# A change to a kernel

A Trainium2 kernel in Tile. Each change is traced through the code before it is run; then its result is given, and at the end why.

## The inputs

From the reference program:

~~~python
D_MODEL = 1024
BATCH = 1
SEQ = 1024
DEPTH = 2
CHUNK = 64
N_LEFT_CHUNKS = 8
BAND = (N_LEFT_CHUNKS + 1) * CHUNK
HEAD_DIM = 64
N_HEADS_A = 8
N_HEADS_B = 8
A_W = N_HEADS_A * HEAD_DIM
B_W = N_HEADS_B * HEAD_DIM
MIX_W = A_W + B_W
REL_CLIP = 256
Q_BLOCK = 128
LRU_WIDTH = D_MODEL
LRU_BLOCKS = 4
LRU_BLOCK_W = LRU_WIDTH // LRU_BLOCKS
CONV_WIDTH = 4
LRU_C = 8.0
D_FF = -(-(8 * D_MODEL) // (3 * 256)) * 256
RMS_EPS = 1e-6
N_ATTN_LAYERS = (DEPTH + 1) // 2
N_REC_LAYERS = DEPTH // 2
kernel_name = "hybrid_chunked_sb_rglru_trunk"
_drawn_inputs = setup_inputs
def setup_inputs(seed: int = 0) -> dict:
    key = jax.random.key(seed)
    ks = jax.random.split(key, 24)
    f32 = jnp.float32
    def nrm(k, shape, fan_in):
        return jax.random.normal(k, shape, f32) * (fan_in ** -0.5)
    def gain(k, shape):
        return 1.0 + 0.05 * jax.random.normal(k, shape, f32)
    u = jax.random.uniform(ks[12], (N_REC_LAYERS, LRU_WIDTH), f32, 0.9, 0.999)
    base = u ** (1.0 / LRU_C)
    lam = jnp.log(base) - jnp.log1p(-base)
    return {
        'x': jax.random.normal(ks[0], (BATCH, SEQ, D_MODEL), f32),
        'attn_w_in': nrm(ks[1], (N_ATTN_LAYERS, D_MODEL, 3 * MIX_W), D_MODEL),
        'attn_rel_bias': 0.2 * jax.random.normal(ks[2], (N_ATTN_LAYERS, N_HEADS_A, 2 * REL_CLIP + 1), f32),
        'attn_w_out': nrm(ks[3], (N_ATTN_LAYERS, MIX_W, D_MODEL), MIX_W),
        'rg_w_in': nrm(ks[4], (N_REC_LAYERS, D_MODEL, 2 * LRU_WIDTH), D_MODEL),
        'rg_conv_w': nrm(ks[5], (N_REC_LAYERS, CONV_WIDTH, 1, LRU_WIDTH), CONV_WIDTH),
        'rg_conv_b': 0.01 * jax.random.normal(ks[6], (N_REC_LAYERS, LRU_WIDTH), f32),
        'rg_w_a': nrm(ks[7], (N_REC_LAYERS, LRU_BLOCKS, LRU_BLOCK_W, LRU_BLOCK_W), LRU_BLOCK_W),
        'rg_b_a': 0.01 * jax.random.normal(ks[8], (N_REC_LAYERS, LRU_BLOCKS, LRU_BLOCK_W), f32),
        'rg_w_i': nrm(ks[9], (N_REC_LAYERS, LRU_BLOCKS, LRU_BLOCK_W, LRU_BLOCK_W), LRU_BLOCK_W),
        'rg_b_i': 0.01 * jax.random.normal(ks[10], (N_REC_LAYERS, LRU_BLOCKS, LRU_BLOCK_W), f32),
        'rg_lambda': lam,
        'rg_w_out': nrm(ks[11], (N_REC_LAYERS, LRU_WIDTH, D_MODEL), LRU_WIDTH),
        'norm_mix_pre': gain(ks[13], (DEPTH, D_MODEL)),
        'norm_mix_post': gain(ks[14], (DEPTH, D_MODEL)),
        'norm_ffn_pre': gain(ks[15], (DEPTH, D_MODEL)),
        'norm_ffn_post': gain(ks[16], (DEPTH, D_MODEL)),
        'ffn_w_gate': nrm(ks[17], (DEPTH, D_MODEL, D_FF), D_MODEL),
        'ffn_w_up': nrm(ks[18], (DEPTH, D_MODEL, D_FF), D_MODEL),
        'ffn_w_down': nrm(ks[19], (DEPTH, D_FF, D_MODEL), D_FF),
    }
def setup_inputs(seed=0):
    import zlib
    import numpy as np
    out = dict(_drawn_inputs(seed))
    spreads = {}
    factors = {'rg_b_a': 50.485, 'rg_b_i': 28.122}
    for name, (base, spread) in spreads.items():
        noise = np.random.default_rng([zlib.crc32(name.encode()), seed]).standard_normal(out[name].shape)
        drawn = base * np.exp(spread * noise) if base else spread * noise
        out[name] = __import__('jax').numpy.asarray(drawn.astype(out[name].dtype))
    for name, factor in factors.items():
        out[name] = (out[name] * factor).astype(out[name].dtype)
    return out
~~~

## The kernel

This version passes the check below. Parts that the changes do not touch are left out, as marked.

~~~python
from contextlib import ExitStack, contextmanager, nullcontext
import concourse.bass as bass
import concourse.tile as tile
from concourse import mybir
from concourse.masks import make_identity
from concourse._compat import with_exitstack
F32 = mybir.dt.float32
F32R = mybir.dt.float32r
BF16 = mybir.dt.bfloat16
AF = mybir.ActivationFunctionType
ALU = mybir.AluOpType
PSUM = bass.MemoryType.PSUM
P = 128
S = 1024
D = 1024
KT = D // P
HALF = 512
NT = S // P
FF = 2816
NF = FF // P
EPS = 1e-6
BIG = 1e30
class HiddenT:
    def __init__(self, trunk, pool):
        self.nc = trunk.nc
        self.half = [tuple(pool.tile([P, KT, HALF], F32R, tag="hT", bufs=4, name=trunk.uid("hT"))
                           for _ in range(2)) for _ in range(2)]
    def take(self, t, pst, scratch, pool):
        nc = self.nc
        tok = slice((t % 4) * P, (t % 4) * P + P)
        hh, hl = (h[:, :, tok] for h in self.half[t // 4])
        for q, ps in enumerate(pst):
            hi = hh[:, 4 * q:4 * q + 4]
            self.last = nc.scalar.copy(hi, ps).ins
            nc.vector.tensor_tensor(hl[:, 4 * q:4 * q + 4], ps, hi.bitcast(F32), op=ALU.subtract)
class HiddenS:
    GROUPS = ((0, 2), (2, 1), (3, 4))
    def __init__(self, trunk, pool):
        self.nc, self.uid = trunk.nc, trunk.uid
        self.g = [[pool.tile([P, n, 4, 512], F32R, tag=f"b{i}{z}", name=trunk.uid("hS"))
                   for z in range(2)] for i, (_, n) in enumerate(self.GROUPS)]
        self.f = {}
    def op(self, i, z, kt):
        for (i0, n), g in zip(self.GROUPS, self.g):
            if i0 <= i < i0 + n:
                return g[z][:, i - i0, kt, :]
    def take(self, t, ps, scratch, pool):
        nc = self.nc
        cols = slice((t % 4) * P, (t % 4) * P + P)
        def new(tag, bufs):
            return pool.tile([P, 2, 4, P], F32, tag=tag, bufs=bufs, name=self.uid(tag))
        def cast(o, x):
            self.last = nc.scalar.copy(o, x).ins
        def sub(o, x, y):
            nc.vector.tensor_tensor(o, x, y, op=ALU.subtract)
        def split(h, l, src):
            cast(h, src)
            sub(l, src, h.bitcast(F32))
        b0, b1, b2 = self.g
        if t < 4:
            f = self.f[t] = new("f", 2)
            for q in range(2):
                split(b0[0][:, q, :, cols], b0[1][:, q, :, cols], ps[q])
                cast(f[:, q], ps[q])
            return
        b12, b22 = ps
        f, e = self.f[t - 4], new("e", 1)
        cast(e[:, 1], b12)
        sub(f[:, 0], b12, f[:, 0])
        split(b1[0][:, 0, :, cols], b1[1][:, 0, :, cols], b22)
        sub(e[:, 1], b22, e[:, 1])
        sub(e[:, 0], b22, f[:, 0])
        sub(f[:, 1], f[:, 1], e[:, 0])
        for src, i in ((e, slice(1, 3)), (f, slice(0, 4, 3))):
            split(b2[0][:, i, :, cols], b2[1][:, i, :, cols], src)
class Trunk:
    def __init__(self, ctx, tc, io):
        self.ctx, self.tc, self.nc, self.io = ctx, tc, tc.nc, io
        nc = self.nc
        self.const = ctx.enter_context(tc.tile_pool(name="const", bufs=1))
        self.main = ctx.enter_context(tc.tile_pool(name="main", bufs=1))
        self.dram = ctx.enter_context(
            tc.tile_pool(name="dram", bufs=1, space=bass.MemoryType.DRAM))
        c = self.const
        self.ident = c.tile([P, P], F32, name="ident")
        make_identity(nc, self.ident)
        self.neghalf = c.tile([P, 1], F32, name="neghalf")
        nc.vector.memset(self.neghalf, -0.5)
        self.zero = c.tile([P, 1], F32, name="zero")
        nc.vector.memset(self.zero, 0.0)
        self.gcol = c.tile([P, 3, KT], F32, name="gcol")
# ... lines 92 to 94 left out
    def pool(self, name, side="left"):
        with self.tc.tile_pool(name=name, bufs=1, side=side, reuse_waits="tile") as p:
            yield p
    def uid(self, s):
        self.n += 1
        return f"{s}{self.n}"
    def split(self, src, a, b, gain=None):
        nc, m = self.nc, self.main
        raw = m.tile([P, 1024], F32, tag="raw", bufs=3, name=self.uid("raw"))
        nc.sync.dma_start(raw.rearrange("p (a b) -> p a b", a=a), src)
        if gain is not None:
            v = raw.rearrange("p (a b) -> p a b", a=a)
            nc.vector.tensor_tensor(v, v, gain.rearrange("p (a o) -> p a o", o=1).to_broadcast([P, a, b]),
                                    op=ALU.mult)
        hi = m.tile([P, 1024], F32R, tag="w", bufs=8, name=self.uid("whi"))
        lo = m.tile([P, 1024], F32R, tag="w", bufs=8, name=self.uid("wlo"))
        nc.scalar.copy(hi, raw)
        nc.vector.tensor_tensor(lo, raw, hi.bitcast(F32), op=ALU.subtract)
        return (hi.rearrange("p (a b) -> p a b", a=a),
                lo.rearrange("p (a b) -> p a b", a=a))
    def proj_T(self, ps, w, cols, hT, half):
        nc = self.nc
        wh, wl = w
        hh, hl = hT.half[half]
        for kt in range(KT):
            nc.tensor.matmul(ps, wh[:, kt, cols], hh[:, kt, :], start=kt == 0, stop=False)
            nc.tensor.matmul(ps, wh[:, kt, cols], hl[:, kt, :], start=False, stop=False)
            nc.tensor.matmul(ps, wl[:, kt, cols], hh[:, kt, :], start=False, stop=kt == KT - 1)
    def rstd(self, pool, parts, junk):
        nc = self.nc
        rs = pool.tile([P, 1], F32, tag="rs", bufs=4, name=self.uid("rs"))
        ss = [pool.tile([P, 1], F32, tag="ss", bufs=4, name=self.uid("ss")) for _ in parts]
        for p, o in zip(parts, ss):
            nc.scalar.activation(junk, p, AF.Square, accum_out=o)
        if len(parts) == 2:
            nc.gpsimd.tensor_tensor(ss[0], ss[0], ss[1], op=ALU.add)
        nc.gpsimd.tensor_scalar(rs, ss[0], 1.0 / D, EPS, op0=ALU.mult, op1=ALU.add)
        nc.gpsimd.tensor_tensor(rs, rs, self.neghalf, op=ALU.pow)
        return rs
    def gain(self, pool, tag, vec, bufs=1):
        g = pool.tile([P, D], F32, tag=tag, bufs=bufs, name=self.uid("g"))
        self.load(g, vec.rearrange("(o d) -> o d", o=1).to_broadcast([P, D]))
        return g
    def load(self, dst, src):
        if self.mark is None:
            return self.nc.sync.dma_start(dst, src)
        with self.tc.issue_after(self.mark):
            return self.nc.sync.dma_start(dst, src)
    def pre_norm(self, pool, x, h, g, sink, t, psum):
        nc = self.nc
        rs = self.rstd(pool, [x], h)
        if g is None:
            nc.scalar.activation(h, x, AF.Copy, scale=rs)
        else:
            nc.vector.scalar_tensor_tensor(h, x, rs, g, op0=ALU.mult, op1=ALU.mult)
        pst = []
        for q in range(2):
            ps = psum()
            for j in range(4):
                kt = 4 * q + j
                nc.tensor.transpose(ps[:, j * P:(j + 1) * P], h[:, kt * P:(kt + 1) * P], self.ident)
            pst.append(ps.rearrange("p (a b) -> p a b", a=4))
        sink.take(t, pst, h, pool)
    def post_norm(self, ms, mg, x_src, x_dst, t, gpost, sink, pool, g=None):
        nc = self.nc
        x = pool.tile([P, D], F32, tag="nx", bufs=2, name=self.uid("x"))
        self.load(x, x_src[t * P:(t + 1) * P, :])
        junk = pool.tile([P, D // len(ms)], BF16, tag="junk", bufs=1, name=self.uid("junk"))
        if mg is ms[0][1]:
            rs = self.rstd(pool, [m for _, m in ms], junk)
        for c, m in ms:
            nc.vector.tensor_tensor(mg[:, c], m, gpost[:, c], op=ALU.mult)
        if mg is not ms[0][1]:
            rs = self.rstd(pool, [m for _, m in ms], junk)
        nc.vector.scalar_tensor_tensor(x, mg, rs, x, op0=ALU.mult, op1=ALU.add)
        nc.sync.dma_start(x_dst[t * P:(t + 1) * P, :], x)
        if sink is not None:
            self.pre_norm(pool, x, mg, g, sink, t, self.psum_t)
    def attention(self, x_src, w_in, bias_t, o_dst, hT):
        nc, tc = self.nc, self.tc
        with ExitStack() as ctx:
            ap = ctx.enter_context(tc.tile_pool(name="att", bufs=1, reuse_waits="tile"))
            prp = ctx.enter_context(tc.tile_pool(name="attproj", bufs=1, space=PSUM, reuse_waits="tile"))
            pp = ctx.enter_context(tc.tile_pool(name="attp", bufs=1, space=PSUM, reuse_waits="tile"))
            def w_cols(c0, n):
                return w_in[:, c0:c0 + n].rearrange("(k p) c -> p k c", p=P)
            vbase = [1024, 1280, 2560, 2816]
            def v_weights(grp):
                wv = w_cols(vbase[grp], 256)
                return [self.split(wv[:, 4 * j:4 * j + 4, :], 4, 256) for j in range(2)]
            def v_tile(grp, w, vt, t2):
                ps = prp.tile([P, 512], F32, tag="proj", bufs=2, name=self.uid("psv"))
# ... lines 187 to 200 left out
            def v_alloc():
                return [ap.tile([P, NT, P], F32, tag="v", bufs=3, name=self.uid("v")) for _ in range(2)]
            def project(p):
                qb, kb = (p * P, 512 + p * P) if p < 4 else (1536 + (p - 4) * P, 2048 + (p - 4) * P)
                st = [[ap.tile([P, S], F32R, tag="st", bufs=12, name=self.uid("st"))
                       for _ in range(3)] for _ in range(2)]
                for which, c0 in ((0, qb), (1, kb)):
                    w = self.split(w_cols(c0, P), KT, P)
                    for half in range(2):
                        ps = prp.tile([P, 512], F32, tag="proj", bufs=2, name=self.uid("psq"))
# ... lines 211 to 227 left out
            def attend(p, st, vt):
                bias = [None, None]
                if p < 4:
                    for h in range(2):
                        b = ap.tile([P, 640], F32, tag="bias", bufs=2, name=self.uid("bias"))
# ... lines 233 to 237 left out
                for i in range(NT):
# ... lines 239 to 241 left out
                    if i % 4 == 0:
                        ops = pp.tile([P, 512], F32, tag="o", bufs=1, name=self.uid("pso"))
# ... lines 244 to 246 left out
                    for h in range(2):
                        qs, k1, k2 = st[h]
                        q = qs[:, i * P:(i + 1) * P]
                        if p < 4 and h == 1:
                            pr = ap.tile([P, 640], F32, tag="nata", bufs=3, name=self.uid("pr"))
                        else:
                            pr = ap.tile([P, 1024], F32, tag="nat", bufs=4, name=self.uid("pr"))
                        if p < 4:
                            mn = [ap.tile([P, 1], F32, tag="mn", bufs=8, name=self.uid("mn")) for _ in range(n_c)]
                            sm = ap.tile([P, 1], F32, tag="sm", bufs=4, name=self.uid("sm"))
                        for c in range(n_c):
                            if p == seq[-1] and h == 1:
                                sc = prp.tile([P, 512], F32, tag="proj", bufs=2, name=self.uid("sc"))[:, :w]
                            else:
                                sc = pp.tile([P, 512], F32, tag="sc", bufs=3, name=self.uid("sc"))[:, :w]
# ... lines 262 to 291 left out
                    for b0 in range(0, len(blocks), 4):
                        bl = blocks[b0:b0 + 4]
                        tr = pp.tile([P, 512], F32, tag="tr", bufs=2, name=self.uid("tr"))
                        pt = ap.tile([P, 512], F32, tag="pt", bufs=3, name=self.uid("pt"))
# ... lines 296 to 309 left out
                    if i % 4 == 3:
                        ob = ap.tile([P, 512], F32, tag="ob", bufs=1, name=self.uid("ob"))
# ... lines 312 to 316 left out
            for t in range(NT):
                x = ap.tile([P, D], F32, tag="st", bufs=12, name=self.uid("x0"))
# ... lines 319 to 323 left out
            for t, x in enumerate(xt):
                h = ap.tile([P, D], F32, tag="st", bufs=12, name=self.uid("h0"))
                with tc.issue_after(hT.last) if t == 1 else nullcontext():
                    self.pre_norm(ap, x, h, g, hT, t,
                                  lambda: pp.tile([P, 512], F32, tag="tr", bufs=2, name=self.uid("pst")))
# ... lines 329 to 341 left out
    def psum(self):
        return self.pp.tile([P, 512], F32, tag="mm", bufs=6, name=self.uid("ps"))
    def psum_t(self):
        return self.pp.tile([P, 512], F32, tag="tr", bufs=2, name=self.uid("pst"))
    def out_product(self, ap, aT, w, x_src, x_dst, gpost_v, g_v, sink, kts):
        nc = self.nc
        wv = [w[kt * P:(kt + 1) * P, :].rearrange("p (a b) -> p a b", a=2) for kt in range(KT)]
        def act(kt, ts, a):
            i = 0
            while i < len(ts):
                n = 1
                while i + n < len(ts) and ts[i + n] == ts[i] + n:
                    n += 1
                nc.sync.dma_start(a[:, i * P:(i + n) * P], aT[kt][:, ts[i] * P:(ts[i] + n) * P])
                i += n
            return a
        def matmuls(ps, passes, first, last):
            for n in range(2):
                for i, (x, y) in enumerate(passes):
                    nc.tensor.matmul(ps[n], x, y[:, n, :], start=first and i == 0,
                                     stop=last and i == len(passes) - 1)
        def norm(t, ps):
            mg = ap.tile([P, D], F32, tag="mg", bufs=2, name=self.uid("mg"))
            ms = [(slice(i * 512, (i + 1) * 512), p) for i, p in enumerate(ps)]
            self.post_norm(ms, mg, x_src, x_dst, t, gpost, sink, ap, g)
        gpost = g = None
        bufs = {"act": 2, "ah": 3, "al": 3}
        for ts in ((0, 1, 4), (2, 3, 5)):
            pst = [[self.psum() for _ in range(2)] for _ in range(3)]
            for kt in kts:
                if g is None and kt == kts[0]:
                    first = self.apool.tile([P, 3, 384], F32, tag="first", name=self.uid("first"))
                    a, ah, al = first[:, 0], first[:, 1].bitcast(F32R), first[:, 2].bitcast(F32R)
                else:
                    a, ah, al = (ap.tile([P, 384], F32 if n == "act" else F32R, tag=n, bufs=bufs[n], name=self.uid(n))
                                 for n in bufs)
                act(kt, ts, a)
                wh, wl = self.split(wv[kt], 2, 512)
                nc.scalar.copy(ah, a)
                nc.vector.tensor_tensor(al, a, ah.bitcast(F32), op=ALU.subtract)
                for t in range(3):
                    tok = slice(t * P, (t + 1) * P)
                    matmuls(pst[t], [(ah[:, tok], wh), (ah[:, tok], wl), (al[:, tok], wh)],
                            kt == kts[0], kt == kts[-1])
            if g is None:
                gpost = self.gain(ap, "gpost", gpost_v)
                g = self.gain(self.apool, "first", g_v)
            for i in ((0, 1, 2) if ts[0] == 0 else (0, 2, 1)):
                norm(ts[i], pst[i])
        rows, acts = [], []
        for i, kt in enumerate(kts):
            raw = self.main.tile([P, 2, 512], F32, tag="w", bufs=8, name=self.uid("raw"))
            nc.sync.dma_start(raw, wv[kt])
            rows.append(raw)
            n = ("ah", "al", "act")[i % 3]
            acts.append(act(kt, (6, 7), ap.tile([P, 384], F32, tag=n, bufs=bufs[n], name=self.uid("act"))[:, :2 * P]))
        for t in range(2):
            ps = [self.psum() for _ in range(2)]
            for i in range(KT):
                matmuls(ps, [(acts[i][:, t * P:(t + 1) * P], rows[i])], i == 0, i == KT - 1)
            norm(6 + t, ps)
    def gate_up(self, ap, hS, wg, wu, gO):
        nc, tt = self.nc, self.nc.vector.tensor_tensor
        n_op = [0]
        def operand(src):
            pool, tag, bufs = (self.main, "w", 8) if n_op[0] % 14 < 8 else (ap, "w2", 6)
            n_op[0] += 1
            t = pool.tile([P, 2, 4, P], F32R, tag=tag, bufs=bufs, name=self.uid("q"))
            self.last = nc.scalar.copy(t[:, 0], src).ins
            tt(t[:, 1], src, t[:, 0].bitcast(F32), op=ALU.subtract)
            return t
        def raw():
            return self.main.tile([P, 2, 4, P], F32, tag="raw", bufs=3, name=self.uid("raw"))
        def rows(w, k, c0, n):
            return w[k * 512:(k + 1) * 512, c0:c0 + n].rearrange("(k p) c -> p k c", p=P)
        def product(a, i):
            ps = self.psum()
            for kt in range(4):
                bh, bl = hS.op(i, 0, kt), hS.op(i, 1, kt)
                nc.tensor.matmul(ps, a[:, 0, kt, :], bh, start=kt == 0, stop=False)
                nc.tensor.matmul(ps, a[:, 0, kt, :], bl, start=False, stop=False)
                nc.tensor.matmul(ps, a[:, 1, kt, :], bh, start=False, stop=kt == 3)
            return ps
        def begin(w, j):
            r = raw()
            for k in range(2):
                nc.sync.dma_start(r[:, k], rows(w, k, j * 256, P))
            a11, a12 = operand(r[:, 0]), operand(r[:, 1])
            return product(a11, 0), product(a12, 1)
        def sums(p1, p2):
            c = [ap.tile([P, 512], F32, tag="c", bufs=11, name=self.uid("c")) for _ in range(4)]
            nc.scalar.copy(c[1], p1)
            tt(c[0], p2, c[1], op=ALU.add)
            return c
        def blocks(w, j, begun=None, after=None):
            a = []
            for k in range(2):
                r = raw().rearrange("p z k c -> p (z k c)").rearrange("p (k c) -> p k c", k=4)
                nc.sync.dma_start(r, rows(w, k, j * 256, 256))
                a.append(r)
            a11, a21 = a[0][:, :, 0:P], a[0][:, :, P:256]
            a12, a22 = a[1][:, :, 0:P], a[1][:, :, P:256]
            with self.tc.issue_after(after) if after else nullcontext():
                if begun is None:
                    begun = [product(operand(a11), 0), None]
                    begun[1] = product(operand(a12), 1)
                q = {}
                q["A22"] = operand(a22)
                tt(a22, a21, a22, op=ALU.add)
                tt(a21, a11, a21, op=ALU.subtract)
                tt(a11, a22, a11, op=ALU.subtract)
                q["S2"] = operand(a11)
                q["S3"] = operand(a21)
                q["S1"] = operand(a22)
                tt(a12, a12, a11, op=ALU.subtract)
                q["S4"] = operand(a12)
            c = sums(*begun) if len(begun) == 2 else begun
            _, u2, u3, c22 = c
            tt(u2, product(q["S2"], 4), u2, op=ALU.add)
            tt(u3, product(q["S3"], 5), u2, op=ALU.add)
            p5 = product(q["S1"], 3)
            tt(u2, p5, u2, op=ALU.add)
            tt(c22, p5, u3, op=ALU.add)
            tt(u2, product(q["S4"], 2), u2, op=ALU.add)
            tt(u3, product(q["A22"], 6), u3, op=ALU.add)
            return c
        begun = {}
        for i in range(4):
            w, j = (wg, wu)[i % 2], i // 2
            begun[i] = begin(w, j)
            if i < 2:
                begun[i] = sums(*begun[i])
        for j in range(NF // 2):
            cg = blocks(wg, j, begun.get(2 * j))
            for o in cg:
                nc.scalar.activation(o, o, AF.Silu)
            cu = blocks(wu, j, begun.get(2 * j + 1), hS.last if j == 0 else None)
            for o, u in zip(cg, cu):
                tt(o, u, o, op=ALU.mult)
            a11, a21, a12, a22 = cg
            s1, s2, s4, _ = cu
            tt(s1, a21, a22, op=ALU.add)
            tt(a21, a11, a21, op=ALU.subtract)
            tt(s2, s1, a11, op=ALU.subtract)
            tt(s4, a12, s2, op=ALU.subtract)
            for name, o in (("A11", a11), ("S2", s2), ("S3", a21), ("S1", s1), ("A22", a22),
                            ("S4", s4), ("A12", a12)):
                nc.sync.dma_start(gO[name][:, j] if name == "A12" else gO[name][j], o)
    def down(self, l, gO, x_src, x_dst, make_sink):
        nc, io = self.nc, self.io
        w = io["ffn_w_down"][l]
        NP = NF // 2
        tt = nc.vector.tensor_tensor
        def block(j, row, c0=0, n=D):
            return w[(2 * j + row) * P:(2 * j + row + 1) * P, c0:c0 + n]
        def split(pool, tag, bufs, src):
            t = pool.tile([P, 2, 512], F32R, tag=tag, bufs=bufs, name=self.uid("o"))
            nc.scalar.copy(t[:, 0], src)
            tt(t[:, 1], src, t[:, 0].bitcast(F32), op=ALU.subtract)
            return t
        def matmuls(ps, a, b, first, last):
            nc.tensor.matmul(ps, a[0], b[:, 0], start=first, stop=False)
            nc.tensor.matmul(ps, a[0], b[:, 1], start=False, stop=False)
            nc.tensor.matmul(ps, a[1], b[:, 0], start=False, stop=last)
        def product(operands, first=0):
            ps = [self.psum() for _ in range(4)]
            js = [*range(first, NP), *range(first)]
            for j in js:
                a, b = operands(j)
                for t in range(4):
                    tok = slice(t * P, (t + 1) * P)
                    matmuls(ps[t], (a[:, 0, tok], a[:, 1, tok]), b, j == js[0], j == js[-1])
            return ps
        main = self.main
        with self.pool(f"d{l}") as ap:
            m1, m2 = ([ap.tile([P, D], F32, tag="m", bufs=8, name=self.uid("m")) for _ in range(4)]
                      for _ in range(2))
            lo, hi = slice(0, 512), slice(512, D)
            with self.pool(f"da{l}", "right") as da:
                ts = [da.tile([P, 3, 512], F32, tag="t", bufs=NP, name=self.uid("t")) for _ in range(NP)]
                n_op = [0]
                def sp(src):
                    n_op[0] += 1
                    return split(*((ap, "wb", 4) if n_op[0] % 3 == 0 else (main, "w", 8)), src)
                def fetch(name, j, src=None):
                    r = main.tile([P, 2, 512], F32, tag="raw", bufs=3, name=self.uid("raw"))
                    self.mark = nc.sync.dma_start(r[:, 0], gO[name][j]).ins
                    if src is not None:
                        nc.sync.dma_start(r[:, 1], src)
                    return r[:, 0], r[:, 1]
                def rest(j):
                    self.load(ts[j][:, 0:2], block(j, 0).rearrange("p (a b) -> p a b", a=2))
                    tt(ts[j][:, 1], ts[j][:, 1], ts[j][:, 0], op=ALU.subtract)
                def p1(j):
                    a, b = fetch("A11", j, block(j, 0, 0, 512) if j < 4 else None)
                    if j >= 4:
                        b = ts[j][:, 0]
                        rest(j)
                    return sp(a), sp(b)
                def p6(j):
                    a, b22 = fetch("S2", j, block(j, 1, 512, 512))
                    tt(ts[j][:, 2], b22, ts[j][:, 1], op=ALU.subtract)
                    if 4 <= j < 8:
                        rest(j - 4)
                    return sp(a), sp(ts[j][:, 2])
                def p7(j):
                    t = ts[j][:, 0]
                    tt(t, ts[j][:, 2], t, op=ALU.subtract)
                    return sp(fetch("S3", j)[0]), sp(t)
                def p5(j):
                    return sp(fetch("S1", j)[0]), sp(ts[j][:, 1])
                def p4(j):
                    a, b21 = fetch("A22", j, block(j, 1, 0, 512))
                    tt(b21, ts[j][:, 2], b21, op=ALU.subtract)
                    return sp(a), sp(b21)
                for m, ps in zip(m1, product(p1)):
                    nc.scalar.copy(m[:, lo], ps)
                for m, ps in zip(m1, product(p6, 4)):
                    tt(m[:, hi], ps, m[:, lo], op=ALU.add)
                gpost = self.gain(ap, "gpost", io["norm_ffn_post"][l])
                for m, n, ps in zip(m1, m2, product(p7)):
                    tt(n[:, lo], ps, m[:, hi], op=ALU.add)
                for m, n, ps in zip(m1, m2, product(p5)):
                    tt(m[:, hi], ps, m[:, hi], op=ALU.add)
                    tt(n[:, hi], ps, n[:, lo], op=ALU.add)
                for n, ps in zip(m2, product(p4)):
                    tt(n[:, lo], n[:, lo], ps, op=ALU.subtract)
            with make_sink() as sink:
                def norm(r, a, m):
                    ms, mg = [(slice(0, D), m)], m
                    if r == 0 and sink is None:
                        ms = [(c, m[:, c]) for c in (hi, lo)]
                        mg = ap.tile([P, D], F32, tag="mg", bufs=1, name=self.uid("mg"))
                    self.post_norm(ms, mg, x_src, x_dst, 4 * r + a, gpost, sink, ap)
                for a in range(4):
                    norm(1, a, m2[a])
                def p3(j):
                    r = main.tile([P, 2, 512], F32, tag="raw", bufs=3, name=self.uid("raw"))
                    nc.sync.dma_start(r[:, 0], gO["S4"][j])
                    nc.sync.dma_start(r[:, 1], block(j, 1, 512, 512))
                    return split(main, "w", 8, r[:, 0]), split(ap, "wb", 4, r[:, 1])
                for m, ps in zip(m1, product(p3)):
                    tt(m[:, hi], ps, m[:, hi], op=ALU.add)
                b21 = []
                for j in range(NP):
                    if j % 2 == 0:
                        r = main.tile([P, 2, 512], F32, tag="raw", bufs=3, name=self.uid("raw"))
                    nc.sync.dma_start(r[:, j % 2], block(j, 1, 0, 512))
                    b21.append(split(*((main, "w", 8) if j < 6 else (ap, "wc", 5)), r[:, j % 2]))
                for a in range(4):
                    ops = []
                    for j in range(0, NP, 4):
                        n = min(4, NP - j)
                        r = ap.tile([P, 4, P], F32, tag="act", bufs=2, name=self.uid("act"))[:, :n]
                        self.load(r, gO["A12"][:, j:j + n, a * P:(a + 1) * P])
                        t = ap.tile([P, 2, 4, P], F32R, tag="wb", bufs=4, name=self.uid("o"))
# ... lines 598 to 606 left out
    def recurrent(self, ap, hT, yT):
        nc, io = self.nc, self.io
        w_in = io["rg_w_in"]
        ys = []
        cols = ap.tile([P, KT, 8], F32, name="cols")
        nc.sync.dma_start(cols, io["rg_cols"].rearrange("(k p) c -> p k c", p=P))
        lam = cols[:, :, 7]
        sp = ap.tile([P, KT], F32, name="sp")
        e1 = ap.tile([P, KT], F32, name="e1")
        ap.tile([P, KT], F32, name="edge_rg")
        l1 = ap.tile([P, KT], F32, name="l1")
        nc.scalar.activation(e1, lam, AF.Abs)
        nc.scalar.activation(e1, e1, AF.Exp, scale=-1.0)
# ... lines 620 to 625 left out
        psum = self.psum
        def w_load(c0):
            return self.split(w_in[:, c0:c0 + P].rearrange("(k p) c -> p k c", p=P), KT, P, self.gcol[:, 2])
        def act(*a, **k):
            with self.tc.issue_after(self.last) if self.last else nullcontext():
                self.last = nc.scalar.activation(*a, **k).ins
        self.last = None
        def tmp(z):
            return ap.tile([P, S], F32, tag="ri", bufs=5, name=self.uid("ri"))
        xcs = {}
        def xr(cs):
            ws = {c: w_load(1024 + c * P) for c in cs}
            carry = {c: ap.tile([P, 3], F32, tag="carry", bufs=4, name=self.uid("carry")) for c in cs}
            for c in cs:
                xcs[c] = [ap.tile([P, S], F32, tag="xc", bufs=3, name=self.uid("xc"))]
            for half in range(2):
                for c in cs:
                    xc = xcs[c][0]
                    xh, xl = [ap.tile([P, HALF], F32R, tag="xh", bufs=11, name=self.uid("xh"))
# ... lines 645 to 665 left out
        def gates(b):
# ... lines 667 to 692 left out
            for jt in range(2):
                c = 2 * b + jt
                r, i, a = ri[c, 0], ri[c, 1], xcs[c][0]
                a2 = ap.tile([P, S], F32, tag="y", bufs=8, name=self.uid("y"))
# ... lines 697 to 702 left out
        def gp(c):
            w = w_load(c * P)
            for half in range(2):
                hs = slice(half * HALF, (half + 1) * HALF)
                ps = psum()
                self.proj_T(ps, w, slice(0, P), hT, half)
                t = ap.tile([P, 512], F32, tag="gt", bufs=1, name=self.uid("gt"))
                act(t, ps, AF.Gelu_apprx_tanh)
                nc.vector.tensor_tensor(ys[c][:, hs], ys[c][:, hs], t, op=ALU.mult)
            nc.sync.dma_start(yT[c], ys[c])
# ... lines 713 to 723 left out
    def run(self, out, stop=None):
        io, tc, nc, ctx = self.io, self.tc, self.nc, self.ctx
        x = io["x"]
        oT = [self.dram.tile([P, S], F32, name=f"oT{p}") for p in range(8)]
        yT = [self.dram.tile([P, S], F32, name=f"yT{c}") for c in range(KT)]
        xs = [self.dram.tile([S, D], F32, name=f"xs{i}") for i in range(3)] + [out]
        if stop is not None:
            xs[stop] = out
        pool = self.pool
        ctx.enter_context(tc.tile_pool(name="edge", bufs=1, side="right")).tile([P, 48], F32, name="edge")
        with pool("h0", "right") as hp:
            self.attention(x, io["attn_w_in"], io["bias_t"], oT, HiddenT(self, hp))
        self.pp = ctx.enter_context(tc.tile_pool(name="pp", bufs=1, space=PSUM, reuse_waits="tile"))
        def ffn(l, hS):
            gO = {n: [self.dram.tile([P, 512], F32, name=f"g{n}_{l}_{j}") for j in range(NF // 2)]
                  for n in ("A11", "S2", "S3", "S1", "A22", "S4")}
            gO["A12"] = self.dram.tile([P, NF // 2, 512], F32, name=f"gA12_{l}")
            with pool(f"f{l}") as ap:
                self.gate_up(ap, hS, io["ffn_w_gate"][l], io["ffn_w_up"][l], gO)
            return gO
        self.apool = ctx.enter_context(tc.tile_pool(name="first", bufs=1, side="right", reuse_waits="tile"))
        nc.sync.dma_start(self.gcol, io["gcol"])
        with pool("s0") as sp:
            hS = HiddenS(self, sp)
            with pool("o0", "right") as ap:
                self.out_product(ap, oT,
                                 io["attn_w_out"], x, xs[0], io["norm_mix_post"][0],
                                 io["norm_ffn_pre"][0], hS, [4, 5, 6, 7, 0, 1, 2, 3])
            if stop == 0:
                return
            gO = ffn(0, hS)
        with ExitStack() as c:
            sinks = []
            @contextmanager
            def sink():
                sinks.append(HiddenT(self, c.enter_context(pool("h1", "right"))))
                yield sinks[0]
            self.down(0, gO, xs[0], xs[1], sink)
            if stop == 1:
                return
            with pool("rg") as ap:
                self.recurrent(ap, sinks[0], yT)
        with pool("s1") as sp:
            hS = HiddenS(self, sp)
            with pool("o2", "right") as ap:
                self.out_product(ap, yT,
                                 io["rg_w_out"], xs[1], xs[2], io["norm_mix_post"][1],
                                 io["norm_ffn_pre"][1], hS, list(range(KT)))
            if stop == 2:
                return
            gO = ffn(1, hS)
        self.down(1, gO, xs[2], xs[3], nullcontext)
@with_exitstack
def trunk_kernel(ctx: ExitStack, tc: tile.TileContext, io, out, stop=None):
    Trunk(ctx, tc, io).run(out, stop)
def layout(inputs):
    import numpy as np
    a = {k: np.ascontiguousarray(v) for k, v in inputs.items()}
    o = {"x": a["x"][0], "attn_w_in": a["attn_w_in"][0], "attn_w_out": a["attn_w_out"][0],
         "rg_w_in": a["rg_w_in"][0], "rg_w_out": a["rg_w_out"][0]}
    idx = np.clip(768 + np.arange(P)[:, None] - np.arange(640)[None, :], 0, 512)
    o["bias_t"] = a["attn_rel_bias"][0][:, idx]
    o["rg_cols"] = np.concatenate(
        [a["rg_conv_w"][0, :, 0, :].T, a["rg_conv_b"][0][:, None], a["rg_b_a"][0].reshape(D, 1),
         a["rg_b_i"][0].reshape(D, 1), a["rg_lambda"][0][:, None]], axis=1)
    o["rg_w_ai"] = np.stack([a["rg_w_a"][0], a["rg_w_i"][0]], axis=1)
    o["gcol"] = np.concatenate([a["norm_ffn_pre"], a["norm_mix_pre"][1:]]).reshape(3, KT, P).transpose(2, 0, 1)
    for n in ("norm_mix_pre", "norm_mix_post", "norm_ffn_pre", "norm_ffn_post", "ffn_w_gate", "ffn_w_up", "ffn_w_down"):
        o[n] = a[n]
    return {k: np.ascontiguousarray(v) for k, v in o.items()}
def kernel(**inputs):
    import concourse.bacc as _bacc
    import concourse.tile as _tile
    from concourse import mybir as _mybir
    from concourse.bass_utils import run_bass_kernel_spmd as _run
    nc = _bacc.Bacc("TRN2", target_bir_lowering=False, num_devices=1)
    arrays, io = {}, {}
    for name, a in layout(inputs).items():
        arrays[f"in_{name}_dram"] = a
        io[name] = nc.dram_tensor(f"in_{name}_dram", a.shape, _mybir.dt.from_np(a.dtype), kind="ExternalInput").ap()
    out = nc.dram_tensor("out_0_dram", (S, D), F32, kind="ExternalOutput").ap()
    with _tile.TileContext(nc, schedule_with_timeline_sim=True) as tc:
        trunk_kernel(tc, io, out)
    r = _run(nc, [arrays], core_ids=[0])
    return r.results[0]["out_0_dram"].reshape(1, S, D)
~~~

## The check

Each version is built for the chip and then run in the instruction-level simulator with its race detector on. The run must end, and the outputs must be finite and agree with the reference within bounds. A version can fail by a data race, a semaphore race, a deadlock, NaN or inf, wrong values, a read of memory that it has not written, or a refusal by the build. The simulator fills memory that was never written with NaN and refuses most reads of bytes that still belong to an earlier tile. Tile gives a tile its slot at its first write; tiles of one tag take their slots in the order in which the code first writes them, while other ready work may be reordered; a deadlock over slots is found when the kernel is built.

## Change 1, to the kernel above

~~~diff
--- before.py
+++ after.py
@@ -57,14 +57,14 @@
             cast(h, src)
             sub(l, src, h.bitcast(F32))
         b0, b1, b2 = self.g
-        if t < 4:
-            f = self.f[t] = new("f", 2)
+        if t >= 4:
+            f = self.f[t - 4] = new("f", 2)
             for q in range(2):
                 split(b0[0][:, q, :, cols], b0[1][:, q, :, cols], ps[q])
                 cast(f[:, q], ps[q])
             return
         b12, b22 = ps
-        f, e = self.f[t - 4], new("e", 1)
+        f, e = self.f[t], new("e", 1)
         cast(e[:, 1], b12)
         sub(f[:, 0], b12, f[:, 0])
         split(b1[0][:, 0, :, cols], b1[1][:, 0, :, cols], b22)
@@ -155,7 +155,7 @@
                 nc.tensor.transpose(ps[:, j * P:(j + 1) * P], h[:, kt * P:(kt + 1) * P], self.ident)
             pst.append(ps.rearrange("p (a b) -> p a b", a=4))
         sink.take(t, pst, h, pool)
-    def post_norm(self, ms, mg, x_src, x_dst, t, gpost, sink, pool, g=None):
+    def post_norm(self, ms, mg, x_src, x_dst, t, gpost, sink, pool):
         nc = self.nc
         x = pool.tile([P, D], F32, tag="nx", bufs=2, name=self.uid("x"))
         self.load(x, x_src[t * P:(t + 1) * P, :])
@@ -169,7 +169,7 @@
         nc.vector.scalar_tensor_tensor(x, mg, rs, x, op0=ALU.mult, op1=ALU.add)
         nc.sync.dma_start(x_dst[t * P:(t + 1) * P, :], x)
         if sink is not None:
-            self.pre_norm(pool, x, mg, g, sink, t, self.psum_t)
+            self.pre_norm(pool, x, mg, None, sink, t, self.psum_t)
     def attention(self, x_src, w_in, bias_t, o_dst, hT):
         nc, tc = self.nc, self.tc
         with ExitStack() as ctx:
@@ -343,7 +343,7 @@
         return self.pp.tile([P, 512], F32, tag="mm", bufs=6, name=self.uid("ps"))
     def psum_t(self):
         return self.pp.tile([P, 512], F32, tag="tr", bufs=2, name=self.uid("pst"))
-    def out_product(self, ap, aT, w, x_src, x_dst, gpost_v, g_v, sink, kts):
+    def out_product(self, ap, aT, w, x_src, x_dst, gpost_v, sink, kts):
         nc = self.nc
         wv = [w[kt * P:(kt + 1) * P, :].rearrange("p (a b) -> p a b", a=2) for kt in range(KT)]
         def act(kt, ts, a):
@@ -360,16 +360,17 @@
                 for i, (x, y) in enumerate(passes):
                     nc.tensor.matmul(ps[n], x, y[:, n, :], start=first and i == 0,
                                      stop=last and i == len(passes) - 1)
-        def norm(t, ps):
-            mg = ap.tile([P, D], F32, tag="mg", bufs=2, name=self.uid("mg"))
+        def norm(t, ps, own=True):
+            mg = (ap.tile([P, D], F32, tag="mg", bufs=2, name=self.uid("mg")) if own else
+                  self.main.tile([P, D], F32, tag="w", bufs=8, name=self.uid("mg")))
             ms = [(slice(i * 512, (i + 1) * 512), p) for i, p in enumerate(ps)]
-            self.post_norm(ms, mg, x_src, x_dst, t, gpost, sink, ap, g)
-        gpost = g = None
+            self.post_norm(ms, mg, x_src, x_dst, t, gpost, sink, ap)
+        gpost = None
         bufs = {"act": 2, "ah": 3, "al": 3}
-        for ts in ((0, 1, 4), (2, 3, 5)):
+        for ts in ((4, 5, 0), (6, 7, 1)):
             pst = [[self.psum() for _ in range(2)] for _ in range(3)]
             for kt in kts:
-                if g is None and kt == kts[0]:
+                if gpost is None and kt == kts[0]:
                     first = self.apool.tile([P, 3, 384], F32, tag="first", name=self.uid("first"))
                     a, ah, al = first[:, 0], first[:, 1].bitcast(F32R), first[:, 2].bitcast(F32R)
                 else:
@@ -383,37 +384,47 @@
                     tok = slice(t * P, (t + 1) * P)
                     matmuls(pst[t], [(ah[:, tok], wh), (ah[:, tok], wl), (al[:, tok], wh)],
                             kt == kts[0], kt == kts[-1])
-            if g is None:
+            if gpost is None:
                 gpost = self.gain(ap, "gpost", gpost_v)
-                g = self.gain(self.apool, "first", g_v)
-            for i in ((0, 1, 2) if ts[0] == 0 else (0, 2, 1)):
-                norm(ts[i], pst[i])
+            for i in ((0, 1, 2) if ts[0] == 4 else (0, 2, 1)):
+                norm(ts[i], pst[i], i > 0)
         rows, acts = [], []
         for i, kt in enumerate(kts):
             raw = self.main.tile([P, 2, 512], F32, tag="w", bufs=8, name=self.uid("raw"))
             nc.sync.dma_start(raw, wv[kt])
             rows.append(raw)
             n = ("ah", "al", "act")[i % 3]
-            acts.append(act(kt, (6, 7), ap.tile([P, 384], F32, tag=n, bufs=bufs[n], name=self.uid("act"))[:, :2 * P]))
+            acts.append(act(kt, (2, 3), ap.tile([P, 384], F32, tag=n, bufs=bufs[n], name=self.uid("act"))[:, :2 * P]))
         for t in range(2):
             ps = [self.psum() for _ in range(2)]
             for i in range(KT):
                 matmuls(ps, [(acts[i][:, t * P:(t + 1) * P], rows[i])], i == 0, i == KT - 1)
-            norm(6 + t, ps)
-    def gate_up(self, ap, hS, wg, wu, gO):
+            norm(2 + t, ps)
+    def gate_up(self, ap, hS, wg, wu, gain, gO):
         nc, tt = self.nc, self.nc.vector.tensor_tensor
+        rings = [("w", 8)] * 8 + [("w2", 6)] * 6
         n_op = [0]
-        def operand(src):
-            pool, tag, bufs = (self.main, "w", 8) if n_op[0] % 14 < 8 else (ap, "w2", 6)
+        def operand(src, scaled=True):
+            tag, bufs = rings[n_op[0] % 14]
             n_op[0] += 1
-            t = pool.tile([P, 2, 4, P], F32R, tag=tag, bufs=bufs, name=self.uid("q"))
-            self.last = nc.scalar.copy(t[:, 0], src).ins
-            tt(t[:, 1], src, t[:, 0].bitcast(F32), op=ALU.subtract)
+            t = (self.main if tag == "w" else ap).tile([P, 2, 4, P], F32R, tag=tag, bufs=bufs, name=self.uid("q"))
+            if scaled:
+                nc.scalar.copy(t[:, 0], src)
+                tt(t[:, 1], src, t[:, 0].bitcast(F32), op=ALU.subtract)
+            else:
+                src, k0 = src
+                for k in range(4):
+                    g = gain[:, k0 + k:k0 + k + 1]
+                    nc.scalar.activation(t[:, 0, k], src[:, k], AF.Copy, scale=g)
+                    nc.vector.scalar_tensor_tensor(t[:, 1, k], src[:, k], g, t[:, 0, k].bitcast(F32),
+                                                   op0=ALU.mult, op1=ALU.subtract)
             return t
-        def raw():
-            return self.main.tile([P, 2, 4, P], F32, tag="raw", bufs=3, name=self.uid("raw"))
-        def rows(w, k, c0, n):
-            return w[k * 512:(k + 1) * 512, c0:c0 + n].rearrange("(k p) c -> p k c", p=P)
+        def raw(w, k, c0, n, into=None):
+            src = w[k * 512:(k + 1) * 512, c0:c0 + n].rearrange("(k p) c -> p k c", p=P)
+            if into is None:
+                into = self.main.tile([P, 4, n], F32, tag="raw", bufs=3, name=self.uid("raw"))
+            nc.sync.dma_start(into, src)
+            return into
         def product(a, i):
             ps = self.psum()
             for kt in range(4):
@@ -423,63 +434,70 @@
                 nc.tensor.matmul(ps, a[:, 1, kt, :], bh, start=False, stop=kt == 3)
             return ps
         def begin(w, j):
-            r = raw()
+            r = self.main.tile([P, 2, 4, P], F32, tag="raw", bufs=3, name=self.uid("raw"))
+            a = [operand((raw(w, k, j * 256, P, r[:, k]), 4 * k), False) for k in range(2)]
+            return product(a[0], 0), product(a[1], 1)
+        def blocks(w, j, begun, silu, after=None):
+            a = [raw(w, k, j * 256, 256) for k in range(2)]
             for k in range(2):
-                nc.sync.dma_start(r[:, k], rows(w, k, j * 256, P))
-            a11, a12 = operand(r[:, 0]), operand(r[:, 1])
-            return product(a11, 0), product(a12, 1)
-        def sums(p1, p2):
-            c = [ap.tile([P, 512], F32, tag="c", bufs=11, name=self.uid("c")) for _ in range(4)]
-            nc.scalar.copy(c[1], p1)
-            tt(c[0], p2, c[1], op=ALU.add)
-            return c
-        def blocks(w, j, begun=None, after=None):
-            a = []
-            for k in range(2):
-                r = raw().rearrange("p z k c -> p (z k c)").rearrange("p (k c) -> p k c", k=4)
-                nc.sync.dma_start(r, rows(w, k, j * 256, 256))
-                a.append(r)
+                with self.tc.issue_after(after) if after else nullcontext():
+                    for i in range(4):
+                        nc.scalar.activation(a[k][:, i], a[k][:, i], AF.Copy, scale=gain[:, 4 * k + i:4 * k + i + 1])
             a11, a21 = a[0][:, :, 0:P], a[0][:, :, P:256]
             a12, a22 = a[1][:, :, 0:P], a[1][:, :, P:256]
-            with self.tc.issue_after(after) if after else nullcontext():
-                if begun is None:
-                    begun = [product(operand(a11), 0), None]
-                    begun[1] = product(operand(a12), 1)
-                q = {}
-                q["A22"] = operand(a22)
-                tt(a22, a21, a22, op=ALU.add)
-                tt(a21, a11, a21, op=ALU.subtract)
-                tt(a11, a22, a11, op=ALU.subtract)
-                q["S2"] = operand(a11)
-                q["S3"] = operand(a21)
-                q["S1"] = operand(a22)
-                tt(a12, a12, a11, op=ALU.subtract)
-                q["S4"] = operand(a12)
-            c = sums(*begun) if len(begun) == 2 else begun
-            _, u2, u3, c22 = c
-            tt(u2, product(q["S2"], 4), u2, op=ALU.add)
+            q = {}
+            if begun is None:
+                q["A11"] = operand(a11)
+                q["A12"] = operand(a12)
+            q["A22"] = operand(a22)
+            tt(a22, a21, a22, op=ALU.add)
+            tt(a21, a11, a21, op=ALU.subtract)
+            tt(a11, a22, a11, op=ALU.subtract)
+            q["S2"] = operand(a11)
+            q["S3"] = operand(a21)
+            q["S1"] = operand(a22)
+            tt(a12, a12, a11, op=ALU.subtract)
+            q["S4"] = operand(a12)
+            c = [ap.tile([P, 512], F32, tag="c", bufs=11, name=self.uid("c")) for _ in range(4)]
+            c11, u2, u3, c22 = c
+            if begun is None:
+                begun = product(q["A11"], 0), product(q["A12"], 1)
+            if isinstance(begun, tuple):
+                nc.scalar.copy(u2, begun[0])
+                tt(c11, begun[1], u2, op=ALU.add)
+                p1, sum = u2, c11
+            else:
+                p1, sum = begun[:, 0], begun[:, 1]
+            tt(u2, product(q["S2"], 4), p1, op=ALU.add)
             tt(u3, product(q["S3"], 5), u2, op=ALU.add)
             p5 = product(q["S1"], 3)
             tt(u2, p5, u2, op=ALU.add)
             tt(c22, p5, u3, op=ALU.add)
             tt(u2, product(q["S4"], 2), u2, op=ALU.add)
             tt(u3, product(q["A22"], 6), u3, op=ALU.add)
+            c[0] = sum
+            if silu:
+                for o, x in zip((c11, u2, u3, c22), c):
+                    nc.scalar.activation(o, x, AF.Silu)
+                c[0] = c11
             return c
-        begun = {}
+        begun = []
         for i in range(4):
-            w, j = (wg, wu)[i % 2], i // 2
-            begun[i] = begin(w, j)
+            begun.append(begin((wg, wu)[i % 2], i // 2))
             if i < 2:
-                begun[i] = sums(*begun[i])
+                o = self.main.tile([P, 2, 512], F32, tag="w", bufs=8, name=self.uid("first"))
+                nc.scalar.copy(o[:, 0], begun[i][0])
+                tt(o[:, 1], begun[i][1], o[:, 0], op=ALU.add)
+                begun[i] = o
+        n_op[0] = 8
         for j in range(NF // 2):
-            cg = blocks(wg, j, begun.get(2 * j))
-            for o in cg:
-                nc.scalar.activation(o, o, AF.Silu)
-            cu = blocks(wu, j, begun.get(2 * j + 1), hS.last if j == 0 else None)
+            b = begun[2 * j:2 * j + 2] if j < 2 else (None, None)
+            cg = blocks(wg, j, b[0], True)
+            cu = blocks(wu, j, b[1], False, hS.last if j == 0 else None)
             for o, u in zip(cg, cu):
                 tt(o, u, o, op=ALU.mult)
             a11, a21, a12, a22 = cg
-            s1, s2, s4, _ = cu
+            s4, s1, s2, _ = cu
             tt(s1, a21, a22, op=ALU.add)
             tt(a21, a11, a21, op=ALU.subtract)
             tt(s2, s1, a11, op=ALU.subtract)
@@ -572,7 +590,7 @@
                     if r == 0 and sink is None:
                         ms = [(c, m[:, c]) for c in (hi, lo)]
                         mg = ap.tile([P, D], F32, tag="mg", bufs=1, name=self.uid("mg"))
-                    self.post_norm(ms, mg, x_src, x_dst, 4 * r + a, gpost, sink, ap)
+                    self.post_norm(ms, mg, x_src, x_dst, 4 * (1 - r) + a, gpost, sink, ap)
                 for a in range(4):
                     norm(1, a, m2[a])
                 def p3(j):
@@ -739,7 +757,7 @@
                   for n in ("A11", "S2", "S3", "S1", "A22", "S4")}
             gO["A12"] = self.dram.tile([P, NF // 2, 512], F32, name=f"gA12_{l}")
             with pool(f"f{l}") as ap:
-                self.gate_up(ap, hS, io["ffn_w_gate"][l], io["ffn_w_up"][l], gO)
+                self.gate_up(ap, hS, io["ffn_w_gate"][l], io["ffn_w_up"][l], self.gcol[:, l], gO)
             return gO
         self.apool = ctx.enter_context(tc.tile_pool(name="first", bufs=1, side="right", reuse_waits="tile"))
         nc.sync.dma_start(self.gcol, io["gcol"])
@@ -748,7 +766,7 @@
             with pool("o0", "right") as ap:
                 self.out_product(ap, oT,
                                  io["attn_w_out"], x, xs[0], io["norm_mix_post"][0],
-                                 io["norm_ffn_pre"][0], hS, [4, 5, 6, 7, 0, 1, 2, 3])
+                                 hS, [4, 5, 6, 7, 0, 1, 2, 3])
             if stop == 0:
                 return
             gO = ffn(0, hS)
@@ -768,7 +786,7 @@
             with pool("o2", "right") as ap:
                 self.out_product(ap, yT,
                                  io["rg_w_out"], xs[1], xs[2], io["norm_mix_post"][1],
-                                 io["norm_ffn_pre"][1], hS, list(range(KT)))
+                                 hS, list(range(KT)))
             if stop == 2:
                 return
             gO = ffn(1, hS)
@@ -788,7 +806,7 @@
          a["rg_b_i"][0].reshape(D, 1), a["rg_lambda"][0][:, None]], axis=1)
     o["rg_w_ai"] = np.stack([a["rg_w_a"][0], a["rg_w_i"][0]], axis=1)
     o["gcol"] = np.concatenate([a["norm_ffn_pre"], a["norm_mix_pre"][1:]]).reshape(3, KT, P).transpose(2, 0, 1)
-    for n in ("norm_mix_pre", "norm_mix_post", "norm_ffn_pre", "norm_ffn_post", "ffn_w_gate", "ffn_w_up", "ffn_w_down"):
+    for n in ("norm_mix_pre", "norm_mix_post", "norm_ffn_post", "ffn_w_gate", "ffn_w_up", "ffn_w_down"):
         o[n] = a[n]
     return {k: np.ascontiguousarray(v) for k, v in o.items()}
 def kernel(**inputs):
~~~

### Trace

1. Hunks in order.
- `HiddenS.take`: tokens 4-7 now fill `b0` and the tag `f` tiles (bufs 2); tokens 0-3 read `self.f[t]` and fill `b1`, `b2`.
- `post_norm`: drops `g`; its call of `pre_norm` always passes `None`.
- `out_product`: groups (4,5,0), (6,7,1), tail (2,3); `mg` of tiles 4 and 6 moves to tag `w`; the `g` tile of tag `first` goes.
- `gate_up`: gain `gcol[:, l]` is applied to weight rows; new `o` tiles in `w`; `n_op[0] = 8`; `c` is allocated late; Silu moves into `blocks`; scratch names permute; `issue_after` narrows.
- `down`: token tile `4 * (1 - r) + a`.
- `run`, `layout`: arguments change; `norm_ffn_pre` is no longer its own input.

2. Is `self.f[t]` written before it is read? Take order is 4, 5, 0, then `(0, 2, 1)` of (6,7,1) gives 6, 1, 7, then 2, 3. Tile 4 writes f[0], 5 writes f[1], 0 reads and frees f[0], 6 writes f[2], 1 frees f[1], 7 writes f[3], 2 and 3 read them. At most two are live against `new("f", 2)`. `cols` uses `t % 4`, so t and t+4 pair on the same columns.

3. `act` with the new groups: (4,5,0) gives a run of two, columns 512:768 into `a[:, 0:256]`, then 0:128 into `a[:, 256:384]`. (6,7,1) gives 768:1024 and 128:256. The tail loads 256:512 and calls `norm(2 + t, ps)`. All eight token tiles are covered once, and `pst[i]` goes with `ts[i]`.

4. Can `mg` in `w` (8 slots of 4096 B; `[P, D]` F32 is 4096 B) lock the tag? First-write order: 16 split tiles, mg4, 16 split tiles, mg6, 8 rows.
- mg4 needs one slot, freed when the first group's matmuls end. The second group's matmuls need the six `mm` tiles that norms 4, 5, 0 free; mg4 precedes their weights in tag order.
- The 8 rows are live together, so row 7 needs mg6's slot. mg6 is last read by the transposes in `pre_norm`, which need `tr` slots freed by take 0, and nothing from the tail.
No cycle forms here.

5. Removed `g`: `first` (4608 B, one slot) is freed after its matmuls and reused in the second `out_product`. The guard `gpost is None and kt == kts[0]` is true once per call. `nc.scalar.activation(h, x, AF.Copy, scale=rs)` writes all of `h` before the transposes read it.

6. Is the gain indexed correctly? `layout` gives `gcol[p, l, kt] = norm_ffn_pre[l, kt*128 + p]` for l = 0, 1. `raw(w, k, ...)` places row `k*512 + i*128 + p` at `[p, i]`, that is kt = 4k + i.
- `blocks` uses `gain[:, 4 * k + i:4 * k + i + 1]`: k=0, i=0 is column 0; k=1, i=3 is column 7.
- `begin` passes `4 * k` as `k0` and uses `k0 + k`, the same columns.
- `nc.sync.dma_start(self.gcol, io["gcol"])` in `run` writes it before either use.
Scaling contraction rows of W equals scaling columns of h. `blocks` scales in place before forming a11..a22, and `begin` scales its own separate load, so each product sees the gain once.

7. New operands. `activation(t[:, 0, k], src[:, k], AF.Copy, scale=g)` has SBUF in and out and a `[P, 1]` fp32 pointer. The Trainium skill, ScalarE: Activation LUTs, states that scale may be a per-partition pointer, applied in one fp32 FMA. `scalar_tensor_tensor` computes `src*g - hi`, all operands SBUF from partition 0, so the start partitions match. Both engines round `src*g` once in fp32, so hi + lo rebuilds the scaled weight. On F32R as output of these two forms the Trainium skill does not say. `tt(o[:, 1], begun[i][1], o[:, 0])` and `tt(u2, product(...), p1)` each take one PSUM input.

8. Prologue slots. `w` order: q0, q1, o0, q2, q3, o1, q4..q7. Each q is freed after its product, and only o0 and o1 persist. `mm`: begin 0 and 1 are drained into `o`; begin 2 and 3 hold four of six until j=1, leaving two for j=0. Each j=0 product is drained by the `tt` after it, `p5` by two, so two suffice.

9. Operand rings from `n_op = 8`.
- j=0 wg: 8..12, five `w2` of six.
- j=0 wu: 13 is the sixth `w2`; 14..17 map to `w`, with six free beside o0, o1.
- j=1 wg: 18..21 in `w`, 22 in `w2`. j=1 wu: 23..27 in `w2`.
- j=2: 28..34 are seven `w`; 35 is `w`, 36..41 are six `w2`. This repeats with period 14 up to j=10.
A block never needs more than 7 of `w` or 6 of `w2`. o1 is freed by the j=0 S4 store, which depends on no later operand. `raw` holds two 4096 B tiles per block of three slots, freed by that block's operands.

10. `c` tiles, 11 slots.
- j=0 wg: `p1, sum = begun[:, 0], begun[:, 1]`; `u2` is first written by the S2 add, `c11` by Silu from `sum`, then `c[0] = c11`.
- j=0 wu: `c[0]` stays `o1[:, 1]`; `c11` is never written or read.
- j≥1: `u2` is copied from PSUM, and `c11 = p2 + u2` is read before `u2` is updated.
One trip needs at most 8 slots. `s4, s1, s2, _ = cu` are overwritten only after `tt(o, u, o)` consumed them. s1, s2, s4 are distinct tiles, each written before its read.

11. Does `down` follow the token swap? `b0` is now tokens 512-1023, so a11, a12 hold those tokens and a21, a22 hold tokens 0-511. `m2` is the second token block, and `norm(1, a, m2[a])` gives tile `4*0 + a`, tokens 0-511, for both the residual load and the store. r=0 gives 4 + a for `m1`. The r=0 call would sit in left-out lines of `down`, and any other use of `norm_ffn_pre` in left-out lines there or elsewhere; the printed lines have none.

12. `issue_after(hS.last)` now covers eight ScalarE scalings at j=0. `hS.last` is the last cast of take 3, which depends on nothing in `gate_up`, so the edge points forward. The wider block that was removed carried only NoSync ordering; data dependencies stay with Tile. `self.last` is no longer set in `operand`, and `recurrent` resets it itself. No tag grows in size or count.

13. No fault follows from the printed lines. The riskiest new access is the read of `self.f[t]` under two slots, closed by the order `(0, 1, 2) if ts[0] == 4 else (0, 2, 1)`. Next is mg6 against the eight rows, closed in step 4. What remains open is a builder refusal of the F32R outputs in step 7 and the left-out lines of step 11. The version is expected to pass.

Verdict before the run: it passes the check (chance of passing: 80 in 100).

### Result

The version passed the check.

## Why change 1 passed

A near version deadlocked:

~~~text
DeadlockException: Deadlock detected!
Tile ps1304_6811 (needed by I-6812, InstMatmult from kernel.py::432) is waiting for a slot of tag 'mm' of pool 'pp' (bufs=6); all of that tag's slots are held by ps1280_6653, ps1281_6666, ps1286_6701, ps1287_6714, ps1291_6748, ps1292_6761.
Tile q1330_7033 (needed by I-7034, InstTensorCopy from kernel.py::412) is waiting for a slot of tag 'w' of pool 'main' (bufs=8); all of that tag's slots are held by first1282_6679, q1312_6904, q1313_6907, q1314_6910, q1315_6914, q1327_7021, q1328_7027, q1329_7030.
[cut]
~~~

From that version to this one (the hunks that bear on the fault; 4 others are left out):

~~~diff
--- before.py
+++ after.py
@@ -476,14 +476,18 @@
             tt(u2, product(q["S4"], 2), u2, op=ALU.add)
             tt(u3, product(q["A22"], 6), u3, op=ALU.add)
+            c[0] = sum
             if silu:
-                for o, x in zip(c, (sum, u2, u3, c22)):
+                for o, x in zip((c11, u2, u3, c22), c):
                     nc.scalar.activation(o, x, AF.Silu)
+                c[0] = c11
             return c
-        begun = [begin((wg, wu)[i % 2], i // 2) for i in range(2)]
-        first = self.main.tile([P, 2, 512], F32, tag="w", bufs=8, name=self.uid("first"))
-        begun += [begin((wg, wu)[i % 2], 1) for i in range(2)]
-        nc.scalar.copy(first[:, 0], begun[0][0])
-        tt(first[:, 1], begun[0][1], first[:, 0], op=ALU.add)
-        begun[0] = first
+        begun = []
+        for i in range(4):
+            begun.append(begin((wg, wu)[i % 2], i // 2))
+            if i < 2:
+                o = self.main.tile([P, 2, 512], F32, tag="w", bufs=8, name=self.uid("first"))
+                nc.scalar.copy(o[:, 0], begun[i][0])
+                tt(o[:, 1], begun[i][1], o[:, 0], op=ALU.add)
+                begun[i] = o
         n_op[0] = 8
         for j in range(NF // 2):
~~~

The tightest place is the prologue of `gate_up`. Each `begin` takes two tiles of tag `mm` (`bufs=6`), so four calls take eight. A tile is freed only after its readers finish. The rule comes from the code's `bufs=6` and from the check: tiles of one tag are first written in code order.

Here `if i < 2:` drains begins 0 and 1 into `o` through `nc.scalar.copy(o[:, 0], begun[i][0])` and the add after it. Begins 2 and 3 keep four slots, and two remain for the ten products of j=0.

The near version drains only `begun[0]`, into `first`. Three begins then hold 3 × 2 = 6 slots, which matches the six `ps` holders in the message. Each `begin` takes five names and first1282 follows ps1281, so these are begins 1 to 3; by the same count (two raw, five q and four c names after ps1292) ps1304 is `product(q["S2"], 4)` in `blocks(wg, 0, ...)`.

Begin 1 is drained only by `nc.scalar.copy(u2, begun[0])` and the add after it in the `wu` block. The copy writes a `c` tile ordered after the `wg` block's tiles, whose first write needs ps1304. Begins 2 and 3 are drained later still, so the cycle closes.

The wait of q1330 on `w` likely follows from this: `first` plus seven operands fill the eight slots until products run. On the chip: not run.

The trace in hindsight. Step 8 decided it: two begins drained, four of six `mm` slots held until j=1, two left for j=0. Step 13 named `self.f[t]` as the riskiest access and did not rank the `mm` count, which is where the near version deadlocked.

Step 11 rested on left-out lines, those of `down` for the r=0 call and any for other uses of `norm_ffn_pre`; the pass shows the token swap and the removed input hold. Step 7 had no rule for F32R outputs of `activation` and `scalar_tensor_tensor`; the build accepts them and the simulated values are within bounds. Their behaviour on the chip: not run.

To carry over. When a change starts products early and leaves them in PSUM tiles for a later loop trip, count the tiles of that tag still held when the loop begins. At least one slot must be free for the first new product, unless a held tile's drain can run before it in the first-write order of the destination tag.
